# A change to a kernel

A Trainium2 kernel in Tile. Each change is traced through the code before it is run; then its result is given, and at the end why.

## The inputs

From the reference program:

~~~python
D_MODEL = 1024
BATCH = 1
SEQ = 512
DEPTH = 1
D_MIX = D_MODEL
D_PLE = 256
DA = D_MIX // 2
HA = 4
DA_V = DA // HA
DA_QK = DA_V // 2
DB = D_MIX - DA
HB = 16
DB_H = DB // HB
D_IN = 3 * DA + 3 * DB
GRID_W = 64
WIN_R = 8
WIN_C = 16
Q_COLS = 16
K_COLS = 32
ROPE_THETA = 10000.0
EPS = 1e-6
Q_BLOCK = 128
NEG = -1e30
N_GROUPS = 4
EXPERTS_PER_GROUP = 8
N_EXPERTS = N_GROUPS * EXPERTS_PER_GROUP
TOP_K = 2
D_EXPERT = 512
MOE_BLOCK = 128
DEPTH_2 = 2
CTX_LEN = 256
NORM_EPS = 1e-6
N_MIXERS = 2
GQA_HEADS = 16
GQA_KV_HEADS = 4
GQA_GROUP = GQA_HEADS // GQA_KV_HEADS
GQA_HEAD_DIM = 64
GQA_WIDTH = GQA_HEADS * GQA_HEAD_DIM
GQA_KV_WIDTH = GQA_KV_HEADS * GQA_HEAD_DIM
GQA_IN_COLS = 2 * GQA_KV_WIDTH + 2 * GQA_WIDTH
GQA_CTX_COLS = 2 * GQA_KV_WIDTH
MLA_HEADS = 16
MLA_NOPE = 64
MLA_ROPE = 32
MLA_V = 64
MLA_Q_LORA = 384
MLA_KV_LORA = 256
MLA_WIDTH = MLA_HEADS * MLA_V
MLA_CTX_COLS = MLA_KV_LORA + MLA_ROPE
MLA_IN_COLS = MLA_CTX_COLS + MLA_Q_LORA + MLA_WIDTH
def setup_inputs(seed=0):
    out = dict(first_inputs(seed))
    for name, value in second_inputs(seed + 1).items():
        if name != "x":
            out[name + "_2"] = value
    return out
def setup_inputs(seed=0):
    import zlib
    import numpy as np
    out = dict(_drawn_inputs(seed))
    spreads = {}
    factors = {'g_qa': 3.269,
     'g_ka': 3.58,
     'lam_k2': 8.0,
     'g_qb': 8.0,
     'g_kb': 8.0,
     'rpb': 2.919,
     'g_plg': 8.0,
     'g_ple': 6.802,
     'ctx_2': 7.205,
     'c_ctx_2': 2.834,
     'l0_b_mod_2': 8.0,
     'l0_norm_2': 8.0,
     'l0_q_norm_2': 8.0,
     'l0_k_norm_2': 8.0,
     'l1_b_mod_2': 8.0,
     'l1_norm_2': 8.0,
     'l1_kv_a_norm_2': 8.0,
     'l1_q_a_norm_2': 8.0,
     'l1_w_q_b_2': 4.831,
     'l1_q_norm_2': 8.0,
     'l1_k_nope_norm_2': 8.0,
     'l1_k_rope_norm_2': 8.0}
    for name, (base, spread) in spreads.items():
        noise = np.random.default_rng([zlib.crc32(name.encode()), seed]).standard_normal(out[name].shape)
        drawn = base * np.exp(spread * noise) if base else spread * noise
        out[name] = __import__('jax').numpy.asarray(drawn.astype(out[name].dtype))
    for name, factor in factors.items():
        out[name] = (out[name] * factor).astype(out[name].dtype)
    return out
~~~

## The kernel

This version passes the check below. Parts that the changes do not touch are left out, as marked.

~~~python
import math
from contextlib import ExitStack
from itertools import chain
import concourse.bass as bass
import concourse.tile as tile
from concourse import mybir
from concourse.bass import ds
from concourse.masks import make_identity
from concourse._compat import with_exitstack
F32 = mybir.dt.float32
F32R = mybir.dt.float32r
BF16 = mybir.dt.bfloat16
I32 = mybir.dt.int32
U32 = mybir.dt.uint32
AF = mybir.ActivationFunctionType
OP = mybir.AluOpType
AX = mybir.AxisListType
PSUM = bass.MemoryType.PSUM
DRAM = bass.MemoryType.DRAM
P = 128
S = 512
NC4 = S // P
D = 1024
L = 256
E = 32
FE = 512
SLOT = 64
NBLK = 48
EPS = 1e-6
NEG = -1e30
N_X, N_RAW, N_W, N_Y, N_K, N_2 = 8, 4, 11, 14, 6, 12
LAG_D, LAG_N, LAG_C, LAG_G, LAG_M = 2, 2, 1, 2, 2
PREP_LEAD = 2
# ... lines 34 to 40 stand in the diff
        self.t = tiles
    def hi(self, k, c):
        return self.t[c][0][:, k]
    def lo(self, k, c):
        return self.t[c][1][:, k]
class ByFeat:
    def __init__(self, tiles, per):
        self.t, self.per = tiles, per
    def hik(self, k):
        return self.t[k // self.per][:, 0, k % self.per]
    def lok(self, k):
        return self.t[k // self.per][:, 1, k % self.per]
    def hi(self, k, c):
        return self.hik(k)[:, c * P:(c + 1) * P]
    def lo(self, k, c):
        return self.lok(k)[:, c * P:(c + 1) * P]
@with_exitstack
def block_kernel(ctx: ExitStack, tc: tile.TileContext, I, out, dbg=None):
    nc = tc.nc
    dbg = dbg or (lambda name, ap: None)
    cst = ctx.enter_context(tc.tile_pool(name="cst", bufs=1))
    pool = {t: ctx.enter_context(tc.tile_pool(name=t, bufs=n)) for t, n in
            (("px", N_X), ("praw", N_RAW), ("pw", N_W), ("py", N_Y), ("pk", N_K), ("p2", N_2))}
    sm = ctx.enter_context(tc.tile_pool(name="sm", bufs=2))
    dr = ctx.enter_context(tc.tile_pool(name="dr", bufs=1, space=DRAM))
    psS = ctx.enter_context(tc.tile_pool(name="psS", bufs=2, space=PSUM))
    psT = ctx.enter_context(tc.tile_pool(name="psT", bufs=2, space=PSUM))
    psD = ctx.enter_context(tc.tile_pool(name="psD", bufs=2, space=PSUM))
    def allocator(p):
        def f(shape, dt=F32, name=p):
            return pool[p].tile(shape, dt, name=name, tag=p)
        return f
    XT, RAW, W, Y, K3, T2 = (allocator(p) for p in pool)
    def SM(shape, tag, dt=F32, bufs=2):
        return sm.tile(shape, dt, name=tag, tag=tag, bufs=bufs)
    def S2():
        return psS.tile([P, 2, 512], F32, name="s2", tag="s2")
    def T1(dt=F32):
        return psT.tile([P, 512], dt, name="t1", tag="t1")
    def D1(dt=F32):
        return psD.tile([P, 512], dt, name="d1", tag="d1")
    def TP(dt=F32):
        return (D1 if beside[0] else T1)(dt)
    beside = [False]
    def ap_of(src, offset, dims):
        return bass.AP(tensor=src.tensor, offset=src.offset + offset, ap=dims)
    def row_bc(src, n, offset=0):
        return ap_of(src, offset, [[0, P], [1, n]])
    def load(dst, src):
        nc.sync.dma_start(dst, src)
    store = load
    def load_row(t, src, n, offset=0):
        load(t[0:1], ap_of(src, offset, [[n, 1], [1, n]]))
        def spread():
            for o in range(0, n, 512):
                m = min(512, n - o)
                ps = T1()[:, :m]
                mm(ps, ones_row, t[0:1, o:o + m], True, True)
                copy(t[:, o:o + m], ps)
        return spread
    def rows(c):
# ... lines 102 to 107 left out
    held = dict.fromkeys(eng, 0.0)
    def busy(**us):
        for e, t in us.items():
# ... lines 111 to 114 left out
    def share(**us):
        e = min(us, key=lambda e: held[e] + us[e])
        busy(**{e: us[e]})
# ... lines 118 to 120 left out
    def copy(o, i, on=("act", "dve")):
        us = dict(act=0.06 + 0.83 * kcols(o), dve=0.07 + 1.04 * kcols(o))
        e = share(**{n: us[n] for n in on})
# ... lines 124 to 139 left out
        for _ in range(3):
# ... lines 141 to 144 left out
    class Dense:
        def __init__(self, view, nk, ranges, X=None, ntc=NC4, evac=None, ps=None, place=()):
            self.view, self.nk, self.ranges, self.X, self.ntc, self.evac = view, nk, ranges, X, ntc, evac
            self.place, self.fine, self.solo = list(place), 0, None
            self.ncol = sum(n for _, n in ranges)
            self.raw, self.sp, self.ps = [], [], ps or D1
        def load(self, n=None):
            while 2 * len(self.raw) < self.nk and n != 0:
                k0 = 2 * len(self.raw)
                kn = min(2, self.nk - k0)
# ... lines 155 to 159 left out
                self.raw.append(t)
                n = n and n - 1
            return self
        def split(self, n=None):
            while len(self.sp) < len(self.raw) and n != 0:
# ... lines 165 to 172 left out
                else:
                    t = (self.place.pop(0) if self.place else W)(list(src.shape), F32R, name="whi")
# ... lines 175 to 177 left out
                if self.solo or len(self.sp) < self.fine:
                    lo = [(self.solo or K3)([P, self.ncol], F32R, name="wlo") for _ in range(kn)]
                    for k, t in enumerate(lo):
                        e.tensor_tensor(t, src[:, k], hi[k].bitcast(F32), op=OP.subtract)
                else:
                    t = (self.place.pop(0) if self.place else W)(list(src.shape), F32R, name="wlo")
                    e.tensor_tensor(t, src, whole.bitcast(F32), op=OP.subtract)
                    lo = [t[:, k] for k in range(kn)]
                self.sp.append((hi, lo))
                n = n and n - 1
            return self
        def chunk(self, c):
            o = self.ps()[:, :self.ncol]
            X, nk = self.X, self.nk
            for k in range(nk):
# ... lines 193 to 195 left out
                mm(o, X.lo(k, c), hi, False, k == nk - 1)
            self.evac(c, o)
    lo_flip, lo_mod = [0], [1]
    def run_blocks(ds_, done=None, nxt=()):
        for _ in blocks(ds_, done, nxt):
            pass
    def blocks(ds_, done=None, nxt=()):
        q = list(ds_) + list(nxt)
        q[0].load().split()
        for i, d in enumerate(ds_):
            n = q[i + 1] if i + 1 < len(q) else None
            for c in range(d.ntc):
# ... lines 208 to 210 left out
                yield
            if done:
                done(i)
                yield
    def run_groups(make, step=None):
        for _ in group_steps(make):
# ... lines 217 to 227 left out
    def group_steps(make):
# ... lines 229 to 237 left out
        cur = make[0]()
        for f in cur[0]:
            f()
        for i in range(len(make)):
            _, n, st, end, lag = cur
            nxt = make[i + 1]() if i + 1 < len(make) else None
            prep = ahead(nxt[0]) if nxt else []
            per = -(-len(prep) // max(1, n - 1))
            for c in range(n):
                if lag > 1:
                    advance(lag - 1)
                st[0](c)
                def values(st=st, c=c, end=end if c == n - 1 else None):
                    st[2](c)
                    if end:
                        end()
                late.append((lambda st=st, c=c: st[1](c), values))
                if lag == 1:
                    advance(lag)
                for f in prep[:per]:
                    f()
                prep = prep[per:]
                yield
            cur = nxt
        while pos[1] < len(late):
            if pos[0] < len(late):
                late[pos[0]][0]()
                pos[0] += 1
            if pos[0] - pos[1] > 1 or pos[0] == len(late):
                late[pos[1]][1]()
                pos[1] += 1
    def prepared(make, others, first):
        for _ in range(first):
            next(others, None)
        prep, *rest = make()
        for f in ahead(prep):
            f()
            next(others, None)
        return lambda: ([], *rest)
    def ahead(prep):
        runs = []
        for f in prep:
            if f.__name__ == "stage":
                runs.append([[f], []])
            else:
                runs[-1][1].append(f)
        out = []
        for i in range(len(runs) + PREP_LEAD):
            if i < len(runs):
                out += runs[i][0]
            if i >= PREP_LEAD:
                out += runs[i - PREP_LEAD][1]
        return out
    def make_X(y, nk, dst=None):
        hi, lo = dst or (XT([P, nk, P], F32R, name=s) for s in ("Xhi", "Xlo"))
        for k0 in range(0, nk, 4):
            kn = min(4, nk - k0)
            ps = T1()
            for k in range(kn):
                tr(ps[:, k * P:(k + 1) * P], y[:, k0 + k::nk])
            pv = ps[:, :kn * P].rearrange("p (k t) -> p k t", k=kn)
            nc.scalar.copy(hi[:, k0:k0 + kn], pv)
            sub_lo(lo[:, k0:k0 + kn], pv, hi[:, k0:k0 + kn])
        return hi, lo
    def make_Xs(ys, nk):
        per = 1024 // (nk * P)
        X = []
        for c, y in enumerate(ys):
            if c % per == 0:
                t = [Y([P, min(per, len(ys) - c), nk, P], F32R, name=s) for s in ("Xhi", "Xlo")]
            X.append(make_X(y, nk, [u[:, c % per] for u in t]))
        return ByTok(X)
    def row_norm(x, n):
        ssq = SM([P, 1], "ssq1", bufs=4)
        nc.scalar.activation(junk[:, :n], x, AF.Square, accum_out=ssq)
        return rsq(ssq, 1, 1.0 / n)
    def scaled(y, x, r, g):
        nc.vector.scalar_tensor_tensor(y, x, r, g, op0=OP.mult, op1=OP.mult)
    def bcast_h(g, nh):
        return g[:, None, :].to_broadcast([P, nh, g.shape[-1]])
    def rope(y, A, Bt, q):
        nh, d = y.shape[1], y.shape[2]
        t = T2([P, nh, d], name="rope_t")
        Bb = bcast_h(Bt, nh)
        for a in range(0, d, 2 * q):
            nc.gpsimd.tensor_tensor(t[:, :, a:a + q], y[:, :, a + q:a + 2 * q], Bb[:, :, a:a + q], op=OP.mult)
            nc.gpsimd.tensor_tensor(t[:, :, a + q:a + 2 * q], y[:, :, a:a + q], Bb[:, :, a + q:a + 2 * q], op=OP.mult)
        nc.vector.tensor_tensor(y, y, bcast_h(A, nh), op=OP.mult)
        nc.vector.tensor_tensor(y, y, t, op=OP.add)
    def head_norm(dst, nh, d, view, finish, other=None, tag="pssq", gain=None):
        st = {}
        def evac(c, ps):
            if c == 0:
                st["ssq"] = SM([P, NC4, nh], tag + str(nh), bufs=2)
            st["n"] = c + 1
            pv, y = view(ps), dst(c)
            nc.scalar.copy(y, pv)
            if other:
                other(c, ps)
            sq = T2([P, nh, d], name="sq")
            nc.scalar.activation(sq, y, AF.Square)
            nc.vector.tensor_reduce(st["ssq"][:, c], sq, op=OP.add, axis=AX.X)
        def done():
            n = st["n"]
            r = rsq(st["ssq"][:, :n].rearrange("p c h -> p (c h)"), n * nh, 1.0 / d)
            r = r.rearrange("p (c h) -> p c h", c=n)
            for c in range(n):
                y = dst(c)
                o = 0
                if gain is not None:
                    o = gain.shape[-1]
                    for h in range(nh):
                        scaled(y[:, h, :o], y[:, h, :o], r[:, c, h:h + 1], gain)
                if o < d:
                    nc.vector.tensor_tensor(y[:, :, o:], y[:, :, o:],
                                            r[:, c].unsqueeze(2).to_broadcast([P, nh, d - o]), op=OP.mult)
                if finish:
                    finish(c, y)
        return evac, done
    def stack(dst, src, ntc, view=None, high=None):
        for c0 in range(0, ntc, 4):
            cn = min(4, ntc - c0)
            ps = TP(F32R)
            for c in range(cn):
                x = src(c0 + c)
                n = x.shape[1]
                tr(ps[:n, c * P:(c + 1) * P], x)
            ps = ps[:n, :cn * P].bitcast(F32)
            if view:
                copy(*view(dst, ps))
            else:
                copy(dst[:, c0 * P:(c0 + cn) * P], ps)
            if high is not None:
                copy(high[:, c0 * P:(c0 + cn) * P], ps[64:])
# ... lines 372 to 394 left out
    def attn_pair(ntc, nk, prep, scores, v, gate, OT, k_out, lag):
        nkc, n = nk // P, ntc * P
# ... lines 397 to 399 left out
        def A(c):
            pr = []
            st = SM([P, 2], "ast", bufs=6)
            s2 = S2() if nk <= 512 else None
            for h in range(2):
                ps = s2[:, h, :nk] if nk <= 512 else S2().rearrange("p a k -> p (a k)")[:, 1024 - nk:]
                scores(h, c, ps)
                nc.vector.tensor_reduce(st[:, h:h + 1], ps, op=OP.max, axis=AX.X, negate=True)
                p = ((W, RAW)[h] if nk > 512 else T2)([P, nk], name="pr")
                nc.scalar.activation(p, ps, AF.Exp, bias=st[:, h:h + 1],
                                     accum_out=sums[:, c, h:h + 1])
                pr.append(p)
            busy(act=1.7 * nk / 768, dve=1.75 * nk / 768)
            prs[c] = pr
        def turn(c):
            pr = prs.pop(c)
            PT.append([T2([P, 4, P], name="PT") for _ in range(2 * nkc // 4)])
# ... lines 417 to 421 left out
        def values(c):
            if not po:
                po.append(D1())
# ... lines 425 to 429 left out
        def turn_two(c):
            if c % 2 == 0:
                return
            if not PT:
                PT.extend(W([P, 2, n], name="PT") for _ in range(nkc))
# ... lines 435 to 441 left out
        def values_all(c):
            if c < ntc - 1:
                return
            po.append(D1())
# ... lines 446 to 448 left out
        if nk > 512:
# ... lines 450 to 469 left out
    def split_stack(dst, parts, ntc, dup, alloc=None, outs=None):
        alloc = alloc or (T2 if ntc <= 4 else K3)
        d = parts[0].shape[-1]
        r = P // d
        tiles = []
        def stage():
            tiles.append(alloc([P, ntc, r, d], F32R, name="stg"))
# ... lines 477 to 494 left out
        for i, of in ((2, hi), (3, lo))[:t.shape[-2] - 2]:
            e = share(act=0.1 + 0.83 * kcols(x), dve=0.07 + 0.5 * kcols(x))
            (e.copy if e is nc.scalar else e.tensor_copy)(at(i), at(of).bitcast(F32))
    def segments(nk):
        return [(0, nk)] if nk <= 512 else [(0, nk - 512), (nk - 512, 512)]
    def qk_scores(q, k, nk, kr=None):
        def f(h, c, ps):
            for o, n in segments(nk):
                ops = [(q[h][0], b) for b in k[h]]
                if kr is not None:
                    ops.append((q[h][1], kr))
# ... lines 506 to 526 left out
    def mod_steps(cv):
# ... lines 528 to 533 left out
        yield
        for l in range(2):
# ... lines 536 to 540 left out
            for b in range(6):
                ps = D1()
                for j in range(4):
# ... lines 544 to 548 left out
                    if n < 48:
                        ring.append(ask(n))
                nc.vector.tensor_tensor(ms[:, b], ps[:, :P], bm[:, b], op=OP.add)
                if b < 5:
                    yield
# ... lines 554 to 556 left out
            yield
# ... lines 558 to 566 left out
    def gqa_kv(X, ntc, yk, v, fin, ps=None, gain=None):
        evac, done = head_norm(lambda c: yk[:, c], 4, 64, heads4(0, 256, 64), fin,
                               lambda c, ps: copy(v[:, c], ps[:, 256:]), gain=gain)
        return Dense(w0v, 8, [(0, 512)], X, ntc, evac, ps), done
    def gqa_group(X, ntc, hk, yq, sg, fin, ps=None, gain=None):
        evac, done = head_norm(lambda c: yq[:, c], 4, 64, heads4(0, 256, 64), fin,
                               lambda c, ps: twice_silu(sg[:, c], ps[:, 256:], 256), gain=gain)
        return Dense(w0v, 8, [(512 + 256 * hk, 256), (1536 + 256 * hk, 256)], X, ntc, evac, ps), done
    def mla_in(X, ntc, ya, kr, kvg, krg, rk, ps=None):
# ... lines 576 to 581 left out
        def done():
# ... lines 583 to 591 left out
        return Dense(w1v, 8, [(0, 288)], X, ntc, evac, ps), done
    def mla_kv(X, ntc, hg, yk, v, gn, ps=None):
        def other(c, ps):
            copy(v[:, c].rearrange("p (h d) -> p h d", h=4), ps.rearrange("p (h d) -> p h d", h=4)[:, :, 64:])
        evac, done = head_norm(lambda c: yk[:, c], 4, 64, heads4(0, 512, 64),
                               None, other, gain=gn)
        return Dense(kvb_v, 2, [(hg * 512, 512)], X, ntc, evac, ps), done
    def router(lg, res):
# ... lines 600 to 628 left out
        yield
# ... lines 630 to 673 left out
            V.tensor_tensor(CG, i128[:, None, :w].to_broadcast([P, 8, w]), b3(half_, [P, 8, w]), op=OP.is_equal)
            V.tensor_tensor(CG, CG.bitcast(F32), b3(vtok, [P, 8, w]), op=OP.mult)
            V.tensor_tensor(OG, i128[:, None, :].to_broadcast([P, 8, P]), b3(lane, [P, 8, P]), op=OP.is_equal)
            ps = T1()[:, :w]
            for i in range(8):
                mm(ps, OG[:, i], CG[:, i], i == 0, i == 7)
            g = cst.tile([P, w], I32, name=name)
            V.tensor_scalar(g, ps, float(S), None, op0=OP.add)
            return g
        t = new([P, 8, E])
        pos, qv, ovb, col, sl = [new([P, 8]) for _ in range(5)]
        V.tensor_tensor(t, OH, ps[:, 0, :256].rearrange("p (i e) -> p i e", i=8), op=OP.mult)
        V.tensor_reduce(pos, t, op=OP.add, axis=AX.X)
        V.tensor_scalar(qv, pos, float(SLOT), 1024.0, op0=OP.is_ge, op1=OP.mult)
        V.tensor_tensor(sl, pos, ep64, op=OP.add)
        V.tensor_tensor(sl, sl, qv, op=OP.add)
        res.append(table("gidx", ehf, sl, G))
        yield
        inc, exc, nblk = new([P, E]), new([P, E]), new([P, E])
        ni = new([P, E], I32)
        V.tensor_scalar(ni, ps[:, 1, :E], float(SLOT - 1), None, op0=OP.add)
        V.tensor_scalar(ni, ni, 6, None, op0=OP.logical_shift_right)
        V.tensor_scalar(nblk, ni, 1.0, -1.0, op0=OP.max, op1=OP.add)
        V.tensor_tensor_scan(inc, one_row, nblk, 0.0, OP.mult, OP.add)
        V.tensor_tensor(exc, inc, nblk, op=OP.subtract)
        novf = cst.tile([P, 1], I32, name="novf")
        V.tensor_scalar(novf, inc[:, E - 1:E], 1.0, None, op0=OP.add)
        V.tensor_scalar(novf, novf, 1, None, op0=OP.logical_shift_right)
        V.tensor_tensor(t, OH, exc[:, None, :].to_broadcast([P, 8, E]), op=OP.mult)
        V.tensor_reduce(ovb, t, op=OP.add, axis=AX.X)
        V.tensor_copy(ei, pos)
        V.tensor_scalar(ei, ei, 6, None, op0=OP.logical_shift_right)
        V.tensor_copy(qv, ei)
        V.scalar_tensor_tensor(sl, qv, -float(SLOT), pos, op0=OP.mult, op1=OP.add)
        V.tensor_tensor(ovb, ovb, qv, op=OP.add)
        V.scalar_tensor_tensor(ovb, ovb, E - 1.0, exf, op0=OP.add, op1=OP.subtract)
        V.tensor_scalar(qv, qv, 0.0, None, op0=OP.is_gt)
        V.tensor_tensor(ovb, ovb, qv, op=OP.mult)
        V.tensor_tensor(col, exf, ovb, op=OP.add)
        yidx = cst.tile([P, 8], I32, name="yidx")
        V.scalar_tensor_tensor(yidx, col, float(SLOT), sl, op0=OP.mult, op1=OP.add)
        halves(col, ehf, ep64)
        V.tensor_tensor(sl, sl, ep64, op=OP.add)
        V.tensor_scalar(ehf, ehf, -float(G), None, op0=OP.add)
        oidx = table("oidx", ehf, sl, NBLK // 2 - G)
        a, oe = new([P, 16, E]), new([P, 16])
        V.tensor_tensor(a, inc[:, None, :].to_broadcast([P, 16, E]), b3(i128[:, :16], [P, 16, E]), op=OP.is_le)
        V.tensor_reduce(oe, a, op=OP.add, axis=AX.X)
        ovf_e = cst.tile([P, 16], I32, name="ovf_e")
        V.tensor_scalar(ovf_e, oe, E - 1.0, None, op0=OP.min)
        V.tensor_tensor(gs, gl, b3(gm, [P, NC4, 4]), op=OP.subtract)
        nc.scalar.activation(ge, gs, AF.Exp)
        V.tensor_reduce(gsum, ge, op=OP.add, axis=AX.X)
        V.reciprocal(gate, gsum)
        wts = cst.tile([P, 2, NC4], F32, name="wts")
        e2, rd = new([P, NC4]), new([P, NC4])
        V.tensor_tensor(e2, m8[:, :, 1], m8[:, :, 0], op=OP.subtract)
        nc.scalar.activation(e2, e2, AF.Exp)
        V.tensor_scalar(rd, e2, 1.0, None, op0=OP.add)
        V.reciprocal(rd, rd)
# ... lines 734 to 740 stand in the diff
        X = ByTok([ada_X(cx[c], A, Bs) for c in range(2)])
        g0 = SM([P, 256], "g0", bufs=1)
        load(g0, row_bc(I["R2"], 256))
        qg, kg = g0[:, 0:64], g0[:, 128:192]
        nc.vector.tensor_scalar(qg, qg, 0.125, None, op0=OP.mult)
        yk = T2([P, 2, 4, 64], name="cyk")
# ... lines 747 to 754 stand in the diff
            yield
            for c in range(2):
                d.chunk(c)
            if done:
                done()
            yield
        blk, done = gqa_kv(X, 2, yk, vc, None, ps, kg)
        yield from block(blk, done)
        store(kv0_d[0].rearrange("(c p) n -> p c n", p=P), yk.rearrange("p c h d -> p c (h d)"))
        store(kv0_d[1].rearrange("(c p) n -> p c n", p=P), vc)
        OT = ByFeat([XT([P, 2, 2, L], F32R, name="cot") for _ in range(4)], 2)
        for hk in range(4):
            yq = T2([P, 2, 4, 64], name="cyq")
            sg = T2([P, 2, 256], name="csg")
            blk, done = gqa_group(X, 2, hk, yq, sg, None, ps, qg)
            yield from block(blk, done)
            kS = []
            def pair(pr):
                qS = [[], []]
                prep = split_stack(kS, [yk[:, :, hk]], 2, "k") if pr == 0 else []
                for h in range(2):
                    prep += split_stack(qS[h], [yq[:, :, 2 * pr + h]], 2, "q")
                return attn_pair(2, L, prep, qk_scores(qS, [kS, kS], L), lambda kc, h: vc[:, kc, hk * 64:(hk + 1) * 64],
                                 lambda: sg[:, :, pr * P:(pr + 1) * P].rearrange("p c (h d) -> p c h d", h=2),
                                 OT, 2 * hk + pr, LAG_C)
            yield from group_steps([lambda pr=pr: pair(pr) for pr in range(2)])
        G = mod_row(0, 1, 2)
        wov = I["l0_w_out_2"].rearrange("(c p) n -> p c n", p=P)
        for b in range(2):
            cols = slice(b * 512, (b + 1) * 512)
            def evac(c, ps):
                t = T2([P, 512], name="cy")
                nc.vector.tensor_tensor(t, ps, G[:, cols], op=OP.mult)
                nc.gpsimd.tensor_tensor(cx[c][:, cols], cx[c][:, cols], t, op=OP.add)
            yield from block(Dense(wov, 8, [(b * 512, 512)], OT, 2, evac, ps))
        for c in range(2):
            dbg(f"ctx1_{c}", cx[c])
        A, Bs = mod_row(1, 1, 1), mod_row(1, 1, 0)
        X = ByTok([ada_X(cx[c], A, Bs) for c in range(2)])
        ya = [T2([P, 256], name="cya") for _ in range(2)]
        g1 = Y([P, 896], name="g1")
        load_row(g1, I["R3"], 896)()
        blk, done = mla_in(X, 2, ya, krc, g1[:, 256:512], g1[:, 0:32], None, ps)
# ... lines 798 to 807 stand in the diff
    krc = cst.tile([P, 2, 32], F32, name="krc")
    w_in_v = I["w_in"].rearrange("(p c) n -> p c n", c=8)
    xs = []
    gmix = None
    blk = [Dense(w_in_v, 8, [(b * 512, 512)]) for b in range(6)]
    for c in range(NC4):
        x = Y([P, D], name="xc")
        load(x, I["x"][rows(c), :])
        xs.append(x)
        if c == 0:
            gmix = Y([P, D], name="gmix")
            load(gmix, row_bc(I["g_mix"], D))
            blk[0].load(2)
        if c == 1:
            blk[0].load()
    R1 = Y([P, 576], name="R1")
    load(R1, row_bc(I["R1"], 576))
    tabd = Y([P, 2, NC4, 64], name="tabd")
    load(tabd, I["tab_d"])
    Xt = []
    for c in range(NC4):
        r = row_norm(xs[c], D)
        scaled(xs[c], xs[c], r, gmix)
        Xt.append(make_X(xs[c], 8))
        blk[0].split(1)
    X = ByTok(Xt)
    for d in blk:
        d.X = X
    rq = rope_rows("dq", R1, 0, tabd, 64, 0.125)
    rk = rope_rows("dk", R1, 128, tabd, 64)
    lams = SM([P, 4], "lams", bufs=1)
    lamj = T2([P, 2, 64], name="lamj")
    lam4 = R1[:, 256:512].rearrange("p (a d) -> p a d", a=4)
    nc.vector.tensor_tensor(lamj, lam4[:, 0::2], lam4[:, 1::2], op=OP.mult)
    nc.vector.tensor_reduce(lams[:, 0:2], lamj, op=OP.add, axis=AX.X)
    nc.scalar.activation(lams[:, 0:2], lams[:, 0:2], AF.Exp)
    neglam = cst.tile([P, 1], F32, name="neglam")
    nc.vector.tensor_tensor(lams[:, 2:3], lams[:, 1:2], lams[:, 0:1], op=OP.subtract)
    nc.vector.tensor_scalar(neglam, lams[:, 2:3], -0.2, None, op0=OP.add)
    gsub = cst.tile([P, 1], F32, name="gsub")
    load(gsub, ap_of(I["g_sub"], 0, [[1, P], [1, 1]]))
    nc.vector.tensor_scalar(gsub, gsub, 0.8, None, op0=OP.mult)
    gqk = cst.tile([P, 32], F32, name="gqk")
    nc.vector.scalar_tensor_tensor(gqk, R1[:, 512:544], 32.0 ** -0.5, R1[:, 544:576], op0=OP.mult, op1=OP.mult)
    def two(name):
        t = [Y([P, 2, 512], name=name) for _ in range(2)]
        def f(c):
            return t[c // 2][:, c % 2]
        f.t = t
        return f
    def vh(ps, h):
        return ps.rearrange("p (h d) -> p h d", h=h)
    def vh2(t, h):
        return t.rearrange("p c (h d) -> p c h d", h=h)
    yqa, yka, va = two("yqa"), two("yka"), two("va")
    dones = []
    for i, (y, rt) in enumerate(((yqa, rq), (yka, rk))):
        def fin(c, y_, rt=rt):
            rope(y_, rt[:, 0, c], rt[:, 1, c], 32)
        ev, dn = head_norm(lambda c, y=y: vh(y(c), 8), 8, 64, lambda ps: vh(ps, 8), fin)
        blk[i].evac = ev
        dones.append(dn)
    blk[2].evac = lambda c, ps: copy(va(c), ps)
    dones.append(lambda: None)
    run_blocks(blk[:3], lambda i: dones[i](), blk[3:4])
# ... lines 873 to 886 left out
    def diff_head(h):
        st = [[], []]
        prep = []
        qt = W([P, 2, 512], F32R, name="dq")
        for m in range(2):
            kt = W([P, 2, 512], F32R, name="dk")
            for y, kind, o in ((yqa, "q", [qt[:, m]]), (yka, "k", [kt[:, 0], kt[:, 1]])):
                prep += split_stack(st[m], [vh2(t, 8)[:, :, 2 * h + m] for t in y.t], NC4, kind,
                                    K3 if kind == "k" else None, o)
        r1 = SM([P, NC4], "dr1", bufs=3)
        po, pms = [], {}
        def A(c):
# ... lines 899 to 905 left out
            pm = W([P, 2, 512], name="pm")
# ... lines 907 to 923 left out
        def values(c):
            if not po:
                po.append(D1())
# ... lines 927 to 964 left out
    blk[3].evac, blk[4].evac, blk[5].evac = ev3, ev4, vb_evac
    second = blocks(blk[3:], lambda i: (dn3, dn4, lambda: None)[i]())
    heads = [lambda h=h: diff_head(h) for h in range(4)]
    heads[0] = prepared(heads[0], second, D_PRE)
    for _ in second:
# ... lines 970 to 978 left out
    def nbr_group(g):
# ... lines 980 to 983 left out
        def stage_of(y, u, to, dup):
            def stage():
                t = K3([P, 2, 4, 3, 32], F32R, name="nstg")
                split_rows(t, y.t[u].rearrange("p c (h d) -> p c h d", h=16)[:, :, hs], dup)
                to.append(t.rearrange("p c h a d -> p c h (a d)"))
            return stage
        def turn_of(i, to, dst, box, dup):
            def turn():
                if i % 2 == 0:
                    box.append(W([P, 2, 512], F32R, name="n" + dup))
                s = box[-1][:96, i % 2]
                dst[i].append(s)
# ... lines 996 to 1008 left out
        def A(j):
# ... lines 1010 to 1020 left out
            sc = W([P, 4, 256], name="nsb")
# ... lines 1022 to 1033 left out
        def turn(j):
# ... lines 1035 to 1037 left out
            pT = W([P, 2, 4, P], name="npT")
# ... lines 1039 to 1064 left out
    next(fill)
    w_out_v = I["w_out"].rearrange("(c p) n -> p c n", p=P)
    b_out = [Dense(w_out_v, 8, [(b * 512, 512)], OT, place=() if b else [Y] * 6) for b in range(2)]
# ... lines 1068 to 1071 left out
    def matrix(v, place=None, after=None):
        rows_ = []
        for alloc, n in place or ([(W, 2)] * 4 if v.shape[1] == 8 else [(Y, 1)] * 4):
# ... lines 1075 to 1080 left out
    def early_weights():
        early[0] = [matrix(w13[0][0], [(K3, 1)] * 6 + [(T2, 1)] * 2), matrix(w13[1][0], [(T2, 1)] * 4 + [(W, 2)] * 2)]
    def mod_step():
        units[0] += 1
        if units[0] >= MOD_FROM and (units[0] - MOD_FROM) % 2 == 0:
            next(fill, None)
# ... lines 1087 to 1092 left out
    for _ in fill:
# ... lines 1094 to 1106 left out
    for c in range(NC4):
        hx.append(Y([P, D], name="hx"))
# ... lines 1109 to 1113 left out
    def wo_evac(b):
        cols = slice(b * 512, (b + 1) * 512)
        def f(c, ps):
# ... lines 1117 to 1134 left out
            xn_c.append(xn[:, 0:1])
# ... lines 1136 to 1139 left out
    early[0].append(matrix(w2v[0]))
    run_blocks(b_out)
    next(rout)
    next(rout)
    gidx, = res
    lo_mod[0] = 4
    cx = [Y([P, D], name="cx") for _ in range(2)]
    def passing(v, ring):
        last = [None, None]
        def f(k):
            if last[0] != k:
                ring.append(ring.pop(0))
# ... lines 1152 to 1155 left out
    def expert(w, xT, dst, own=None):
# ... lines 1157 to 1166 left out
        nc.vector.scalar_tensor_tensor(th[:, :256], th[:, 256:], 0.5, ps[:, 256:], op0=OP.mult, op1=OP.mult)
        yield
        pT = T1()
        for c in range(4):
            tr(pT[:64, rows(c)], th[:, c:256:4])
        pTv = pT[:64].rearrange("p (c g s) -> p c g s", c=4, g=2)
        nc.scalar.copy(hT[:64], pTv[:, :, 0])
        nc.vector.tensor_copy(hT[64:], pTv[:, :, 1])
        py = D1()
        for c in range(4):
            for g in range(2):
                mm(py[g * 64:(g + 1) * 64], hT[:, c], w2t(c)[:, g * 512:(g + 1) * 512], c == 0, c == 3)
        copy(y, py)
        for g in range(2):
            store(dst[:, g * 512:(g + 1) * 512], y[g * 64:(g + 1) * 64])
        yield
    def rows_T(x):
        xT = Y([P, 8, P], name="exT")
        for k0 in (0, 4):
            ps = T1()
            for k in range(4):
                tr(ps[:, rows(k)], x[:, k0 + k::8])
            copy(xT[:, k0:k0 + 4], ps.rearrange("p (k s) -> p k s", k=4))
        return xT
    xg = [Y([P, D], name="xg") for _ in range(2)]
    for x in xg:
        nc.vector.memset(x, 0.0)
    def gather(x, src, idx):
        nc.gpsimd.indirect_dma_start(out=x, out_offset=None, in_=src,
                                     in_offset=bass.IndirectOffsetOnAxis(ap=idx, axis=0),
                                     bounds_check=src.shape[0] - 1, oob_is_err=False)
    def overflow():
        n_over = nc.values_load(novf[0:1, 0:1], min_val=0, max_val=8)
        with tc.For_i(0, n_over, 1) as iv:
            r13, r2 = [T2([P, 512], name="wp") for _ in range(3)], [Y([P, D], name="wp") for _ in range(2)]
            ix = SM([P, 1], "oix", I32)
            nc.vector.tensor_copy(ix, oidx[:, ds(iv, 1)])
            xo = Y([P, D], name="xo")
            nc.vector.memset(xo, 0.0)
            gather(xo, xn_d, ix)
            xTo = rows_T(xo)
            own = [T2([P, 512], name="eo") for _ in range(2)]
            for j in range(2):
                ev = nc.sync.value_load(ovf_e[0:1, ds(2 * iv + j, 1)], min_val=0, max_val=E - 1)
                w = [passing(a[ds(ev, 1)].rearrange("o p c n -> p (o c) n"), r)
                     for a, r in zip((*w13, w2v), (r13, r13, r2))]
                dst = y_d[ds(2 * iv + (E + j), 1)].rearrange("o s n -> (o s) n")
                for _ in expert(w, lambda k, j=j: xTo[:, k, j * SLOT:(j + 1) * SLOT], dst, own):
                    pass
    xp, gp = [], []
    def ple_load():
        if not xp:
            gp.append(Y([P, D], name="gple"))
            gp.append(load_row(gp[0], I["g_ple"], D))
            for c in range(NC4):
                x = T2([P, 256], name="px")
                load(x, I["p"][rows(c), :])
                xp.append(x)
    def ple():
        wpv = I["w_ple"].rearrange("(p c) n -> p c n", c=2)
        blks = [Dense(wpv, 2, [(b * 512, 512)]).load().split() for b in range(2)]
        ple_load()
        gp[1]()
        Xp = make_Xs(xp, 2)
        yield
        for b, d in enumerate(blks):
            d.X = Xp
            d.evac = lambda c, ps, b=b: copy(us[c][b], ps)
        for c in range(NC4):
            us.append([(K3 if c < 3 else T2)([P, 512], name="pu") for _ in range(2)])
            ssq = SM([P, 2], "ussq")
            for b in range(2):
                blks[b].chunk(c)
                nc.scalar.activation(junk[:, :512], us[c][b], AF.Square, accum_out=ssq[:, b:b + 1])
            nc.vector.tensor_tensor(ssq[:, 0:1], ssq[:, 0:1], ssq[:, 1:2], op=OP.add)
            r = rsq(ssq[:, 0:1], 1, 1.0 / D)
            nc.vector.tensor_scalar(r, r, 0.5, None, op0=OP.mult)
            for b in range(2):
                scaled(us[c][b], us[c][b], r, gp[0][:, b * 512:(b + 1) * 512])
            yield
# ... lines 1247 to 1253 stand in the diff
          2: [matrix(w, [(XT, 2)] * 4, xn_c[3]) for w in (w13[0][2], w13[1][2])]}
    def weights(e):
        w = ws.setdefault(e, [])
        for i, v in enumerate((*w13, w2v)):
            if len(w) <= i:
                w.append(matrix(v[e]))
        return w
    ws[3] = [matrix(w13[i][3], None, gidx[:, 0:1]) for i in range(2)]
    w_plg_v = I["w_plg"].rearrange("(p c) n -> p c n", c=8)
    b_plg = [Dense(w_plg_v, 8, [(b * 512, 512)]) for b in range(2)]
    gather(xg[0], xn_d, gidx[:, 0:1])
    for _ in rout:
        pass
    _, wts, yidx, oidx, ovf_e, novf = res
    dbg("wts", wts)
    for e in range(PREL):
        weights(e)
    for e in range(E):
        if e == OVF_AT:
            overflow()
        w = weights(e)
        if e % 2 == 0:
            x = xg[(e // 2) % 2]
            if e:
                gather(x, xn_d, gidx[:, e // 2:e // 2 + 1])
            xT = rows_T(x)
        if e == E - 1:
            gplg = Y([P, D], name="gplg")
            gplg_done = load_row(gplg, I["g_plg"], D)
            h2 = [Y([P, D], name="h2") for _ in range(NC4)]
            for c in range(NC4):
                load(h2[c], h_d[rows(c), :])
        if e == PLE_AT:
            ple_load()
        cur = expert(w, lambda k, xT=xT, e=e: xT[:, k, (e % 2) * 64:(e % 2) * 64 + 64], y_d[e])
        next(cur)
        for _ in last or ():
            pass
        last = cur
        while due(e) > 0:
            paid[0] += 1
            next(filler, None)
    for _ in last:
        pass
    while len(us) < PLE_FIRST:
        next(filler)
    Xt = []
# ... lines 1301 to 1316 stand in the diff
        r = row_norm(h, D)
# ... lines 1318 to 1323 stand in the diff
    X = ByTok(Xt)
    A, Bs = mod_row(0, 0, 1), mod_row(0, 0, 0)
    Xt = []
    def plg_evac(b):
        cols = slice(b * 512, (b + 1) * 512)
        def f(c, ps):
            th = T2([P, 512], name="pth")
            nc.scalar.activation(th, ps, AF.Tanh, scale=0.5)
            nc.vector.scalar_tensor_tensor(th, th, 1.0, us[c][b], op0=OP.add, op1=OP.mult)
            nc.vector.tensor_tensor(h2[c][:, cols], h2[c][:, cols], th, op=OP.add)
            if b:
                dbg(f"h3_{c}", h2[c])
                store(h3_d[rows(c), :], h2[c])
                Xt.append(ada_X(h2[c], A, Bs))
        return f
    wkv = Dense(w0v, 8, [(0, 512)])
    for b, d in enumerate(b_plg):
        d.X, d.evac = X, plg_evac(b)
    lo_mod[0] = 1
    run_blocks(b_plg, None, [wkv])
    X = ByTok(Xt)
    R2 = SM([P, 256], "R2", bufs=1)
    load(R2, row_bc(I["R2"], 256))
    taba = Y([P, 2, NC4, 64], name="taba")
    load(taba, I["tab_a"])
    rq = rope_rows("dq", R2, 0, taba, 64, 0.125)
    rk = rope_rows("dk", R2, 128, taba, 64)
    yk = Y([P, NC4, 4, 64], name="gyk")
    vx = Y([P, NC4, 256], name="gvx")
    ykc = T2([P, 2, 4, 64], name="gykc")
    vc = T2([P, 2, 256], name="gvc")
    load(ykc.rearrange("p c h d -> p c (h d)"), kv0_d[0].rearrange("(c p) n -> p c n", p=P))
    load(vc, kv0_d[1].rearrange("(c p) n -> p c n", p=P))
    def rope_fin(rt, q):
        return lambda c, y: rope(y, rt[:, 0, c], rt[:, 1, c], q)
    pieces = [gqa_kv(X, NC4, yk, vx, rope_fin(rk, 16))]
    qg = []
    for hk in range(4):
        yq = Y([P, NC4, 4, 64], name="gyq")
        sg = Y([P, NC4, 256], name="gsg")
        qg.append((yq, sg))
        pieces.append(gqa_group(X, NC4, hk, yq, sg, rope_fin(rq, 16)))
    wkv.X, wkv.evac = X, pieces[0][0].evac
    qkv = blocks([wkv] + [d for d, _ in pieces[1:]], lambda i: pieces[i][1]())
    def v_of(vc, vx, hd):
        return lambda kc: (vc[:, kc] if kc < 2 else vx[:, kc - 2])[:, hd * 64:(hd + 1) * 64]
    OT = ByFeat([XT([P, 2, 1, 512], F32R, name="ot") for _ in range(8)], 1)
    wov = I["l0_w_out_2"].rearrange("(c p) n -> p c n", p=P)
    kS = {}
    def gqa_pair(hk, pr):
        yq, sg = qg[hk]
        qS = [[], []]
        prep = []
        if pr == 0:
            kS[hk] = []
            prep += split_stack(kS[hk], [ykc[:, :, hk], yk[:, :, hk]], 6, "k")
        for h in range(2):
            prep += split_stack(qS[h], [yq[:, :, 2 * pr + h]], NC4, "q")
        vf = v_of(vc, vx, hk)
        return attn_pair(NC4, 768, prep, qk_scores(qS, [kS[hk]] * 2, 768), lambda kc, h: vf(kc),
                         lambda: sg[:, :, pr * P:(pr + 1) * P].rearrange("p c (h d) -> p c h d", h=2), OT, 2 * hk + pr,
                         LAG_G)
    beside[0] = True
    b_out = [Dense(wov, 8, [(b * 512, 512)], OT, place=() if b else [Y] * 8) for b in range(2)]
# ... lines 1388 to 1390 left out
    def gqa_step():
        next(qkv, None)
# ... lines 1393 to 1395 left out
    def residual(l, src, bs, fin, nxt=()):
        G = mod_row(l, 0, 2)
        hx = []
        for c in range(NC4):
            hx.append(Y([P, D], name="hx"))
# ... lines 1401 to 1414 left out
    def fin0(c, x, cols, b):
        if b:
            dbg(f"x1_{c}", x)
            store(x1_d[rows(c), :], x)
            Xt.append(ada_X(x, A, Bs))
    win = Dense(w1v, 8, [(0, 288)])
    residual(0, h3_d, b_out, fin0, [win])
    X = ByTok(Xt)
# ... lines 1423 to 1448 left out
    b_g = [Dense(w1v, 8, [(672 + b * 512, 512)], X, NC4, g_evac(b), place=() if b else [Y] * 4) for b in range(2)]
# ... lines 1450 to 1453 left out
    def mla_group(hg):
        yk = Y([P, NC4, 4, 64], name="myk")
        vx = Y([P, NC4, 256], name="mvx")
        yq = [Y([P, 2, 4, 96], name="yq") for _ in range(2)]
        blk, done = mla_kv(None, NC4, hg, yk, vx, kgn, dense_ps)
# ... lines 1459 to 1462 left out
        def kv_done():
            done()
            for i, t in ((0, yk.rearrange("p c h d -> p c (h d)")), (1, vx)):
                store(kvc_d[i][L:].rearrange("(c p) n -> p c n", p=P)[:, :, hg * 256:(hg + 1) * 256], t)
        def q_done():
            dn()
            for i, t in enumerate(yq):
                store(q_d[i * 2 * P:(i + 1) * 2 * P].rearrange("(c p) n -> p c n", p=P)[:, :, hg * 384:(hg + 1) * 384],
                      t.rearrange("p c h d -> p c (h d)"))
        return [(blk, kv_done), (Dense(qb_v, 3, [(hg * 384, 384)], None, NC4, ev, dense_ps), q_done)]
    def in_done():
        d_in()
        lat["kv"] = make_Xs(ya, 2)
    def qa_done():
# ... lines 1477 to 1479 left out
        lat["q"] = make_Xs(yqa, 3)
# ... lines 1481 to 1487 left out
    grp = [mla_group(hg) for hg in range(4)]
    todo = list(chain(*grp))
    for d, _ in todo:
        d.solo = T2
    def merged():
        for i, _ in enumerate(blocks([win, b_qa], lambda i: (in_done, qa_done)[i](), [todo[0][0]])):
            if i == MLA_FIRST:
                b_g[0].load().split()
            yield
# ... lines 1497 to 1499 left out
        for _ in groups:
            n += 1
            yield
            if n >= MLA_MIX[0] and (n - MLA_MIX[0]) % MLA_MIX[1] == 0:
                next(gates, None)
                yield
        yield from gates
    b_1 = merged()
    def mla_pair(ko):
# ... lines 1509 to 1512 left out
        def stage():
# ... lines 1514 to 1516 left out
            sg.append(t)
        prep = [stage]
        kT = [(K3 if i < 2 or ko % 2 == 0 else XT if ko < 7 else Y)([P, 768], F32R, name="kS") for i in range(4)]
        for h in range(2):
            prep += split_stack(kS[h], [k[:, :, h]], 6, "k", (K3 if ko == 0 else XT if ko < 4 else Y),
# ... lines 1522 to 1527 left out
    b_out = [Dense(wov1, 8, [(b * 512, 512)], OT, place=() if b else [Y] * 8) for b in range(2)]
    late = split_late(b_out[0], 32)
    def mla_step():
        for _ in range(MLA_ST):
            next(b_1, None)
# ... lines 1533 to 1599 left out
def kernel(**inputs):
    import concourse.bacc as _bacc
    from concourse.bass_utils import run_bass_kernel_spmd as _run
    nc = _bacc.Bacc("TRN2", target_bir_lowering=False, num_devices=1)
    arrays = layouts(inputs)
    I = {n: nc.dram_tensor("in_" + n, a.shape, mybir.dt.from_np(a.dtype), kind="ExternalInput").ap()
         for n, a in arrays.items()}
# ... lines 1607 to 1611 left out
~~~

## The check

Each version is built for the chip and then run in the instruction-level simulator with its race detector on. The run must end, and the outputs must be finite and agree with the reference within bounds. A version can fail by a data race, a semaphore race, a deadlock, NaN or inf, wrong values, a read of memory that it has not written, or a refusal by the build. The simulator fills memory that was never written with NaN and refuses most reads of bytes that still belong to an earlier tile. Tile gives a tile its slot at its first write; tiles of one tag take their slots in the order in which the code first writes them, while other ready work may be reordered; a deadlock over slots is found when the kernel is built.

## Change 1, to the kernel above

~~~diff
--- before.py
+++ after.py
@@ -34,7 +34,7 @@
 D_PRE, GQA_PRE, MLA_PRE = 5, 14, 34
 MOD_FROM, EARLY = 2, 30
 CTX_FROM, CTX_RATE, CTX_FINE = 2, 1.65, 3
-PREL, OVF_AT, PLE_AT, PLE_FIRST = 2, 24, 29, 2
+PREL, OVF_AT, PLE_AT, PLE_FIRST = 2, 24, 29, 4
 MLA_ST, MLA_FIRST, MLA_MIX = 2, 8, (1, 3)
 class ByTok:
     def __init__(self, tiles):
@@ -734,7 +734,7 @@
         V.tensor_tensor(wts[:, 0], gate, rd, op=OP.mult)
         V.tensor_tensor(wts[:, 1], wts[:, 0], e2, op=OP.mult)
         res.extend((wts, yidx, oidx, ovf_e, novf))
-    def ctx_path(cx):
+    def ctx_path(cx, ple):
         for c in range(2):
             load(cx[c], I["ctx_2"][rows(c), :])
         A, Bs = mod_row(0, 1, 1), mod_row(0, 1, 0)
@@ -747,8 +747,8 @@
         vc = T2([P, 2, 256], name="cvc")
         def ps():
             return S2()[:, 0]
-        def block(d, done=None):
-            d.fine = CTX_FINE
+        def block(d, done=None, fine=CTX_FINE):
+            d.fine = fine
             d.load()
             yield
             d.split()
@@ -798,10 +798,12 @@
         yield from block(blk, done)
         X2 = make_Xs(ya, 2)
         for hg in range(4):
+            if hg == 2:
+                yield from ple()
             yk = T2([P, 2, 4, 64], name="cyk")
             vc = T2([P, 2, 256], name="cvc")
             blk, done = mla_kv(X2, 2, hg, yk, vc, g1[:, 192:256], ps)
-            yield from block(blk, done)
+            yield from block(blk, done, CTX_FINE if hg < 2 else 0)
             for i, t in ((0, yk.rearrange("p c h d -> p c (h d)")), (1, vc)):
                 store(kvc_d[i][:L].rearrange("(c p) n -> p c n", p=P)[:, :, hg * 256:(hg + 1) * 256], t)
             yield
@@ -1247,7 +1249,7 @@
     def due(e):
         return int(CTX_RATE * max(0, e + 1 - CTX_FROM)) - paid[0]
     us, paid = [], [0]
-    filler = chain(ctx_path(cx), ple())
+    filler = ctx_path(cx, ple)
     last = None
     ws = {0: early[0],
           1: [matrix(w13[0][1], [(RAW, 2)] * 4), matrix(w13[1][1])],
@@ -1301,16 +1303,15 @@
     yks = []
     def fetch(c):
         for k in range(2):
-            yk = Y([P, D], name="yk")
+            yk = W([P, D], name="yk")
             i = k * NC4 + c
             gather(yk, y_d.rearrange("b s n -> (b s) n"), yidx[:, i:i + 1])
             yks.append(yk)
-    fetch(0)
+    for c in range(NC4):
+        fetch(c)
     gplg_done()
     for c in range(NC4):
         h = h2[c]
-        if c + 1 < NC4:
-            fetch(c + 1)
         for k in range(2):
             nc.vector.scalar_tensor_tensor(h, yks[2 * c + k], wts[:, k, c:c + 1], h, op0=OP.mult, op1=OP.add)
         dbg(f"h2_{c}", h)
@@ -1318,6 +1319,7 @@
         x = Y([P, D], name="xp")
         scaled(x, h, r, gplg)
         Xt.append(make_X(x, 8))
+        next(filler, None)
         next(filler, None)
     for _ in filler:
         pass
~~~

### Trace

1. The hunks, in order.
- `PLE_FIRST` goes from 2 to 4; it bounds `while len(us) < PLE_FIRST: next(filler)`.
- `ctx_path` takes `ple` as an argument.
- `block` takes `fine`; it decides between K3 (tag `pk`, 6 slots) and W (tag `pw`, 11 slots) for the `wlo` tiles.
- `ple()` now runs inside `ctx_path`, ahead of `hg == 2`; groups 2 and 3 use `fine` 0. Tags touched, among others: `pw`, `pk`, `p2` (12 slots), `py` (14 slots).
- `filler` is `ctx_path(cx, ple)` alone.
- The gathered `yk` tiles [128, 1024] fp32 move from Y to W, and all eight are fetched before `gplg_done()`.
- A second `next(filler, None)` is added per chunk of the combine loop.

2. Names. `ple` and `us` are defined before `filler` is built, and `ple` is only called when the generator reaches it. `ple_load()` is guarded by `if not xp`, so the call at `e == PLE_AT` and the call in `ple()` load once.

3. Slot size. A `yk` is 1024 × 4 = 4096 bytes per partition. W already holds `W([P, 2, 512], F32R, name="dq")`, also 4096 bytes. No growth in SBUF. The gather writes fp32 into SBUF from GpSimd, legal for an indirect DMA.

4. Count of filler steps. `block` has `d.load(); yield; d.split(); yield; chunks; yield`, so 3 steps. First `gqa_kv`: 3. Each `hk`: 3 plus `group_steps` of 2 pairs × 2 chunks = 4, so 7 × 4 = 28 (31). Two `wov` blocks: 6 (37). `mla_in`: 3 (40). Each `hg`: 3 + 1 = 4. Old order: `hg` 0..3 end at 56, `ple` takes 57 (prep) and 58..61 (chunks). New order: `hg` 0, 1 end at 48, `ple` prep is 49, chunks 50..53, `hg` 2 is 54..57, `hg` 3 is 58..61.

5. Where the expert loop stands. `due(31)` pays up to int(1.65 × 30) = 49. At e = 29 it is int(46.2) = 46, at e = 30 int(47.85) = 47. So `ple_load()` at e = 29 precedes step 49, and step 49 falls at the end of e = 31, after `gplg` and `h2` are allocated. The `while` then runs steps 50..53, until `len(us)` is 4; step 53 ends at its `yield` with `us[3]` scaled. `next(filler)` without default never meets exhaustion.

6. The combine loop. Two steps per chunk: c = 0 takes 54 (load `hg` 2), 55 (split); c = 1 takes 56 (chunks, `done`), 57 (stores); c = 2 takes 58 (load `hg` 3), 59 (split); c = 3 takes 60, 61. `for _ in filler` finds nothing more to emit.

7. Can K3 run out? `us` takes `K3 if c < 3`, 3 × 2 = 6 tiles, all of `pk`, live until `plg_evac`. With `fine` 3, `split` would take K3 for `wlo` at step 55 and wait on readers written later. `CTX_FINE if hg < 2 else 0` makes `len(self.sp) < self.fine` false, and `solo` is None, so `wlo` comes from W. For `hg` 1 the K3 tiles are split at step 46 and read at 47, before `us` begins at 50. The `ple` blocks have `fine` 0 from the constructor. This suspicion is closed by that argument.

8. Can W run out? Eight `yk` are first written in code order and held until their `scalar_tensor_tensor`. Before them, the tiles in `pw` are expert weights and the `ple` splits (2 blocks × `whi`, `wlo` = 4). The last readers of those are the first half of expert 31, in `next(cur)`, and step 53, both written before `fetch`. So 8 of 11 slots can be had, some after a wait that depends on earlier code only. Chunk 0 frees `yks[0]`, `yks[1]`: 6 live. Step 55 takes `whi` and `wlo` (nk = 2, one pair): 8 live. Chunk 1 frees two, step 56 frees the pair: 4. Step 59 takes two more. The peak is 8. A preload of `b_plg` could stand only in printed lines, and none appears before `run_blocks(b_plg, ...)`. The body of `matrix` is left out.

9. Can Y run out? `g1` and `X2` now live to step 60. At step 49 Y holds: `xg` (the tile of pair 15, `xg[1]`, was last read by `rows_T` at e = 30; both are releasable), `cx` (last read at step 37/38, free), `g1` 1, `X2` from `make_Xs(ya, 2)` with per = 1024 // 256 = 4, so 2 tiles, `gple` 1, `gplg` 1, `h2` 4, `xT` 1, `Xp` 2. That is 12. Weights: `matrix` gives `[(Y, 1)] * 4` when `shape[1]` is not 8, which fits `w2v` with 4 chunks. So expert 31 holds 4 Y tiles, for 16.

10. That count needs care. At step 49 `next(cur)` has emitted only the first half of expert 31; its `w2t` matmuls are emitted in `for _ in last` after the loop. The order of first writes: w2 of expert 31 (4), `gplg`, `h2` (4), then `Xp`. At `h2`: `g1`, `X2` × 2, `gple`, `xT`, w2(31) × 4, `gplg`, `h2` × 4 = 14. The w2 tiles of expert 30 are read in `for _ in last` within e = 31, emitted after the `h2` loads; loads sit on the sync queue and these readers need `hT`, a `T1` and a `D1` but no `h2`, so Tile may order them ahead of a load that lacks a slot. The passing code had the same 14 there: step 49 was inside `ctx_path`, with `g1` and `X2` live and `gple` loaded at 29. So 14 fits exactly.

11. The new demand is `Xp`, 2 tiles, at step 49. `xT` is freed after the first half of expert 31 (lines left out): one slot, for `Xhi`. `Xlo` needs a w2(31) tile. Its readers are the `py` matmuls, written later but with no data dependence on `Xp`. They need `hT`, a `T1` for `pT`, a `D1`, and `y`. Tags bind: `pT = T1()` (tag `t1`, 2 slots) is first written after the four `T1` of `make_X` in `make_Xs(xp, 2)`, and after the `spread` tiles.

12. Running `t1` by hand. `make_X` c = 0 takes slot A: transposes, `nc.scalar.copy(hi...)` gets the one free Y slot, `sub_lo(lo..., pv, hi)` reads `pv` and needs a Y slot for `Xlo`. None is free, so A stays held. c = 1 takes slot B; its `sub_lo` writes the same `Xlo` tile and blocks, so B is held. c = 2 has no slot, and `pT` of expert 31 queues behind it. Without `pT` there is no `hT`, no `py` matmul, no release of w2(31). `g1` and `X2` wait for steps 56 and 60, `gple` for steps 50..53, `h2` and `gplg` for the combine, which gathers `y_d[31]`. The cycle closes: `Xlo` → w2(31) → `pT` → `t1` slot → `sub_lo` into `Xlo`. In the old order `ple` began at step 57, after expert 31 was wholly emitted and `g1`, `X2` were free.

13. Remaining places. `p2` at step 56 holds `us[3]` × 2, `yk`, `vc`, `sq`: well under 12. `kvc_d` stores for `hg` 2, 3 still precede their readers in `mla_pair`. `yks[2 * c + k]` indexing is unchanged, and the gathers follow the last `y_d` store in code.

14. Weighing. W, K3 and T2 hold. Y is one slot short at step 49: 13 tiles held plus 2 wanted against 14, with the release path locked behind tag `t1`. The count rests on w2 living in four Y tiles, which the printed `matrix` line gives, and on no further Y release among the omitted lines. The forecast is a deadlock over slots, found when the kernel is built.

Verdict before the run: it deadlocks (chance of passing: 27 in 100).

### Result

The version deadlocked.

~~~text
DeadlockException: Deadlock detected!
Tile raw_9505 (needed by I-9506, InstDMACopy from kernel.py::90) is waiting for a slot of tag 'praw' of pool 'praw' (bufs=4); all of that tag's slots are held by raw_9302, raw_9414, raw_9501, raw_9503.
Tile t1_9086 (needed by I-9087, InstMatmult from kernel.py::106) is waiting for a slot of tag 't1' (without tag= or offset=, a tile's tag is its name) of pool 'psT' (bufs=2); all of that tag's slots are held by t1_9076, t1_9081.
Tile Xlo_9075 (needed by I-9080, InstTensorTensor from kernel.py::126) is waiting for a slot of tag 'py' of pool 'py' (bufs=14); all of that tag's slots are held by Xhi_8467, Xhi_9074, Xlo_8468, g1_8239, gple_8741, gplg_8987, h2_8989, h2_8990, h2_8991, h2_8992, we_8979, we_8981, we_8983, we_8985.
If the tiles on a line above must be live at the same time, raise bufs= for their tag or give some of them another tag.
  line 1610, in kernel: with tile.TileContext(nc, schedule_with_timeline_sim=True) as tc:
~~~

## Trying a fix

Steps 11 and 12 found it. `Xlo_9075` is the missing fifteenth `py` tile, `we_8979` to `we_8985` are expert 31's w2, and `t1_9086` waits behind `t1_9076` and `t1_9081`. The repair here is to write expert 31's second half before `ple` prepares `Xp`.

~~~diff
--- before.py
+++ after.py
@@ -1293,5 +1293,5 @@
             pass
         last = cur
-        while due(e) > 0:
+        while e < E - 1 and due(e) > 0:
             paid[0] += 1
             next(filler, None)
~~~

Steps 48 and 49 move behind `for _ in last`, so the w2 tiles have all their readers written before `Xp`. Y then holds `g1`, two `X2`, `gple`, `gplg` and four `h2`: 9, or 11 with `Xp`, of 14. Earlier experts keep their filler steps. The `praw` wait is likely downstream of the same cycle. The risk is a second shortage in W or T2 in the combine loop, where left-out lines limit the count. Chance of passing: 80 in 100.

The patched version passed the check.

The run confirms that the slot cycle is gone and that the W and T2 shortage feared in the forecast did not show; the patched version was not run on a chip. The patch cures the fault: expert 31's second half is now written before `Xp`. It holds back step 48 too, though only step 49 takes `Xp`. A cap of 48 inside `due` would likely do. That the `we` tiles are w2 rests on left-out lines.

## Why change 1 failed

The rule comes from the message and the code: tiles of one tag are first written in code order, so a step that waits for a slot must not hold back what the release of that slot needs; here it held the slots of another tag. In the kernel before the change `ple()` began at step 57, after expert 31 was wholly written and its w2 tiles had all their readers ahead of `Xp`. The `praw` wait is likely a consequence; it went with the cycle.

On a chip. The build stops while the instructions are being ordered, so no program exists and nothing reaches a chip.

The trace in hindsight. The forecast of a deadlock was right, and steps 11 and 12 decided it. The numbers of step 4 stand on recount.

Step 10 holds, but only by reordering: expert 30's w2 tiles are read after the `h2` loads in code, so the code-order count there is 14 + 4 = 18. The message shows all four `h2` tiles in their slots.

Steps 9 to 11 rested on the left-out bodies of `matrix` and `expert`. Four `we` tiles in `py`, and no `xT` or `xg` among the holders, bear them out. The patched version leaves the `ple` tiles in their tags and changes only when the last filler steps are written, which fits steps 11 and 12.

To carry over. When a generator step that allocates tiles is moved earlier among interleaved work, count the live tiles of each tag at its new position. If a tag is full, check whether every release path needs something that the blocked step holds back, such as its own result, a later tile of the full tag, or a later tile of a tag whose slots it holds.
